# A change to a kernel

A Trainium2 kernel in Tile. Each change is traced through the code before it is run; then its result is given, and at the end why.

## The inputs

From the reference program:

~~~python
D_MODEL = 2048
BATCH = 1
SEQ = 256
DEPTH = 2
HEAD_DIM = 128
N_GROUPS = 4
HEADS_PER_GROUP = D_MODEL // (N_GROUPS * HEAD_DIM)
GROUP_WIDTH = HEADS_PER_GROUP * HEAD_DIM
DIFF_QK_DIM = HEAD_DIM // 2
Q_BLOCK = 128
MOBA_BLOCK = 256
MOBA_TOPK = 3
MOBA_Q_CHUNK = 32
ROPE_THETA = 10000.0
NORM_EPS = 1e-6
DIFF_SUBLN_EPS = 1e-5
FFN_HIDDEN = -(-8 * D_MODEL // (3 * 256)) * 256
SPLIT_SIZES = (GROUP_WIDTH, GROUP_WIDTH, GROUP_WIDTH, HEADS_PER_GROUP,
               GROUP_WIDTH, GROUP_WIDTH, GROUP_WIDTH,
               GROUP_WIDTH, GROUP_WIDTH, GROUP_WIDTH,
               GROUP_WIDTH, GROUP_WIDTH, GROUP_WIDTH)
IN_COLS = sum(SPLIT_SIZES)
kernel_name = 'hybrid_parallel_heads_fox_moba_diff_stickbreak'
_drawn_inputs = setup_inputs
def setup_inputs(seed: int = 0) -> dict:
    key = jax.random.key(seed)
    ks = jax.random.split(key, 16)
    f32 = jnp.float32
    def nrm(k, shape, scale):
        return jax.random.normal(k, shape, f32) * scale
    return {
        'x': nrm(ks[0], (BATCH, SEQ, D_MODEL), 1.0),
        'w_in': nrm(ks[1], (DEPTH, D_MODEL, IN_COLS), D_MODEL ** -0.5),
        'b_fgate': nrm(ks[2], (DEPTH, HEADS_PER_GROUP), 0.1),
        'w_out': nrm(ks[3], (DEPTH, D_MODEL, D_MODEL), D_MODEL ** -0.5),
        'diff_lq1': nrm(ks[4], (DEPTH, DIFF_QK_DIM), 0.1),
        'diff_lk1': nrm(ks[5], (DEPTH, DIFF_QK_DIM), 0.1),
        'diff_lq2': nrm(ks[6], (DEPTH, DIFF_QK_DIM), 0.1),
        'diff_lk2': nrm(ks[7], (DEPTH, DIFF_QK_DIM), 0.1),
        'diff_subln': 1.0 + nrm(ks[8], (DEPTH, HEAD_DIM), 0.02),
        'attn_norm': 1.0 + nrm(ks[9], (DEPTH, D_MODEL), 0.02),
        'w_gate': nrm(ks[10], (DEPTH, D_MODEL, FFN_HIDDEN), D_MODEL ** -0.5),
        'w_up': nrm(ks[11], (DEPTH, D_MODEL, FFN_HIDDEN), D_MODEL ** -0.5),
        'w_down': nrm(ks[12], (DEPTH, FFN_HIDDEN, D_MODEL), FFN_HIDDEN ** -0.5),
        'ffn_norm': 1.0 + nrm(ks[13], (DEPTH, D_MODEL), 0.02),
        'final_norm': 1.0 + nrm(ks[14], (D_MODEL,), 0.02),
    }
def setup_inputs(seed=0):
    import zlib
    import numpy as np
    out = dict(_drawn_inputs(seed))
    spreads = {}
    factors = {'b_fgate': 4.133, 'diff_subln': 5.739, 'ffn_norm': 3.142, 'final_norm': 2.795}
    for name, (base, spread) in spreads.items():
        noise = np.random.default_rng([zlib.crc32(name.encode()), seed]).standard_normal(out[name].shape)
        drawn = base * np.exp(spread * noise) if base else spread * noise
        out[name] = jnp.asarray(drawn.astype(out[name].dtype))
    for name, factor in factors.items():
        out[name] = (out[name] * factor).astype(out[name].dtype)
    return out
~~~

## The kernel

This version passes the check below. Parts that the changes do not touch are left out, as marked.

~~~python
import math
from collections import deque
from contextlib import ExitStack
import numpy as np
import concourse.bass as bass
import concourse.tile as tile
from concourse import mybir
from concourse._compat import with_exitstack
F32 = mybir.dt.float32
F32R = mybir.dt.float32r
BF16 = mybir.dt.bfloat16
AF = mybir.ActivationFunctionType
ALU = mybir.AluOpType
AX = mybir.AxisListType.X
PSUM = bass.MemoryType.PSUM
P = 128
# ... lines 17 to 22 stand in the diff
NJ = D // P
FFN = 5632
NF = FFN // P
NFP = NF // 2
EPS = 1e-6
SUB_EPS = 1e-5
NEG = -3.0e38
ORDER = ("diff", "moba", "fox", "sb")
COL0 = {"fox": 0, "moba": 3 * GW + NH, "diff": 6 * GW + NH, "sb": 9 * GW + NH}
FG0 = 3 * GW
HEAD0 = {"fox": 0, "moba": 4, "diff": 8, "sb": 12}
def pair_columns(name, which, hp):
    c0 = COL0[name] + (0 if which == "q" else GW) + hp * 2 * HD
# ... lines 36 to 44 left out
C_ID = 1024
C_ONE = C_ID + P
# ... lines 47 to 50 left out
C_NONE = C_NU + P
C_MQ = C_NONE + P
C_MK = C_MQ + P
C_ALL = C_MK + P
# ... lines 55 to 65 left out
    for at, m in ((C_ID, i == j), (C_ONE, i == i + 0 * j), (C_U, i > j), (C_TRI, i <= j), (C_SL, i < j)):
# ... lines 67 to 72 left out
V_GA, V_GF, V_WF, V_SUB, V_B, V_LAM = 0, 16, 32, 96, 97, 104
V_LAYER = V_LAM + 4 * 64
V_FIN = DEPTH * V_LAYER
V_ALL = V_FIN + 16
def lay_out(inp):
    x_t = np.ascontiguousarray(inp["x"][0].T.reshape(NJ, P, S).transpose(1, 0, 2))
    vec = np.zeros((P, V_ALL), np.float32)
    blocks = np.empty((sum(n for _, _, n in plan()), P, 1024), np.float32)
    at = 0
# ... lines 82 to 89 left out
    for l in range(DEPTH):
# ... lines 91 to 98 left out
        for kind, what, nb in plan():
# ... lines 100 to 103 left out
            elif kind == "v":
                c0 = COL0[what[1]] + 2 * GW
                put(inp["w_in"][l], every, slice(c0, c0 + GW), 512)
            elif kind == "out":
                order = np.concatenate([HEAD0[g] * P + np.arange(GW) for g in ORDER])
                put(inp["w_out"][l], order, np.arange(what[1] * 256, what[1] * 256 + 256), 256)
            elif kind == "ffn":
                c = slice(what[1] * 256, what[1] * 256 + 256)
                for kb in range(4):
                    rows = slice(kb * 512, kb * 512 + 512)
                    put(inp["w_gate"][l], rows, c, 256)
                    put(inp["w_up"][l], rows, c, 256)
            else:
                put(inp["w_down"][l], every, slice(what[1] * 256, what[1] * 256 + 256), 256)
    vec[:, V_FIN:V_FIN + 16] = inp["final_norm"].reshape(16, P).T
    return {"x_t": x_t, "vec": vec, "w": blocks, "consts": constants()}
def plan():
# ... lines 121 to 130 stand in the diff
    return out
@with_exitstack
def trunk(ctx: ExitStack, tc: tile.TileContext, x_t, vec, w, consts, y_t):
    nc = tc.nc
    V, A, G, T = nc.vector, nc.scalar, nc.gpsimd, nc.tensor
    cp = ctx.enter_context(tc.tile_pool(name="cp", bufs=1))
    big = ctx.enter_context(tc.tile_pool(name="big", bufs=1))
# ... lines 138 to 173 stand in the diff
    ident = cst(C_ID)
    id_bf = cp.tile([P, P], BF16, name="id_bf")
    mq_bf = cp.tile([P, P], BF16, name="mq_bf")
# ... lines 177 to 199 stand in the diff
        state["acc"] = tp.tile([P, S], F32, name="acc", tag="acc", bufs=1)
    def square_sum(j):
        if j == 0:
            A.activation(state["acc"], xs[0], AF.Square)
        else:
# ... lines 205 to 214 stand in the diff
        A.activation(t[:, 0, :n], t[:, 0, :n], AF.Exp, scale=-0.5)
        V.tensor_tensor(t[:, 1, :n], t[:, 0, :n], t[:, 0, :n], op=ALU.mult)
# ... lines 217 to 222 stand in the diff
        for t in range(2):
            T.matmul(pst[:, t:t + 1], acc[:, t * P:(t + 1) * P], cst(C_ONE, 1), start=t == 0, stop=t == 1)
        yield
        v = tp.tile([P, 2], F32, name="v", tag="nv")
# ... lines 227 to 239 stand in the diff
    def attn_norm_steps(l):
        yield from norm_steps()
        rbc = state["rbc"]
        rope = tp.tile([P, 4, S], F32, name="rope", tag="rope", bufs=1)
        for n in range(4):
            V.tensor_tensor(rope[:, n], con[:, n * S:(n + 1) * S], rbc, op=ALU.mult)
        state["rope"] = {"moba": (rope[:, 0], rope[:, 1]), "diff": (rope[:, 2], rope[:, 3])}
    block = 0
    def pair_product(src):
        nonlocal block
        out = ps.tile([P, 2, S], F32, name="pp", tag="mm")
        for kb in range(4):
            run_ahead(block)
            hi, lo = halves.pop(block)
            for kk in range(4):
                k = kb * 4 + kk
                xk = src[k]
                for c in range(2):
                    at = kk * 256 + c * P
                    T.matmul(out[:, c], hi[:, at:at + P], xk[:, S:], start=k == 0 and c == 0, stop=False)
                    T.matmul(out[:, c], lo[:, at:at + P], xk[:, :S], start=False, stop=False)
                    T.matmul(out[:, c], hi[:, at:at + P], xk[:, :S], start=False, stop=k == NJ - 1 and c == 1)
            block += 1
            tick()
        return out
    def v_product():
        nonlocal block
        outs = [ps.tile([P, GW], F32, name=f"pv{t}", tag="mm") for t in range(2)]
        for kb in range(8):
            run_ahead(block)
            hi, lo = halves.pop(block)
            for kk in range(2):
                k = kb * 2 + kk
                wh, wl = hi[:, kk * GW:(kk + 1) * GW], lo[:, kk * GW:(kk + 1) * GW]
                for t in range(2):
                    xhi, xlo = xh[k][:, t * P:(t + 1) * P], xh[k][:, S + t * P:S + (t + 1) * P]
                    T.matmul(outs[t], xlo, wh, start=k == 0, stop=False)
                    T.matmul(outs[t], xhi, wl, start=False, stop=False)
                    T.matmul(outs[t], xhi, wh, start=False, stop=k == NJ - 1)
# ... lines 279 to 285 stand in the diff
            for n in range(len(tags)):
                run_ahead(block)
                hi, lo = halves.pop(block)
                for kk in range(4):
                    k = kb * 4 + kk
# ... lines 291 to 298 stand in the diff
    heads = {}
    def tmp(n, shape, name):
        return big.tile(shape, F32, name=name, tag=f"t{n}")
    def rope_pair(name, out, hp, pp):
        cos, sin = state["rope"][name]
        mc = tp.tile([P, 2, S], F32, name="mc", tag="mc", bufs=1)
        ms = tp.tile([P, 2, S], F32, name="ms", tag="ms", bufs=1)
# ... lines 306 to 312 stand in the diff
            V.tensor_tensor(out[to:to + n, h], mc[r, 0], ms[r, 1], op=ALU.subtract)
            V.tensor_tensor(out[to + n:to + 2 * n, h], mc[r, 1], ms[r, 0], op=ALU.add)
    def plain_pair(out, hp, pp, scale):
        rbc = state["rbc"][:, None, :].to_broadcast([P, 2, S])
        if scale is None:
# ... lines 318 to 323 stand in the diff
        n = 4 // len(s0)
        for i, s in enumerate(s0):
            V.tensor_reduce(mx[:, n * i:n * i + n], s, axis=AX, op=ALU.max, negate=True)
        for i in range(2):
            V.tensor_reduce(mx[:, 4 + 2 * i:6 + 2 * i], s1[i], axis=AX, op=ALU.max, negate=True)
        if scale != 1.0:
            V.tensor_scalar(mx, mx, scale, None, op0=ALU.mult)
        yield
        sums = tp.tile([P, 8], F32, name="sums", tag="sums")
        for u in range(4):
            A.activation(p0[:, u], s0[u // n][:, u % n], AF.Exp, bias=mx[:, u:u + 1], scale=scale, accum_out=sums[:, u:u + 1])
# ... lines 335 to 340 left out
    def transpose_steps(p0, p1, units, t0, t1):
        a = ps.tile([P, 2, S], F32, name="pta", tag="at")
        b = ps.tile([P, 2, P], F32, name="ptb", tag="at")
        for i, u in enumerate(units):
            T.transpose(a[:, i, :P], p0[:, u], ident)
            T.transpose(a[:, i, P:], p1[:, u, :P], ident)
            T.transpose(b[:, i], p1[:, u, P:], ident)
        yield
        A.activation(t0, a, AF.Copy)
        V.tensor_copy(t1, b)
        yield
    def new_mixed(name, hp):
        i = HEAD0[name] // 2 + hp
        return big.tile([P, 2, 2 * S], F32R, name=f"mix{i}", tag=f"m{i}")
# ... lines 355 to 366 stand in the diff
                h = 2 * hp + i
                T.matmul(o[:, i], v[:, 0, h * P:(h + 1) * P], t0[:, h], start=i == 0, stop=False)
                T.matmul(o[:, i, P:], v[:, 1, h * P:(h + 1) * P], t1[:, h], start=False, stop=i == 1)
            m = new_mixed(name, hp)
            yield
            A.activation(m[:, :, :S], o, AF.Copy)
            V.tensor_tensor(m[:, :, S:], o, m[:, :, :S].bitcast(F32), op=ALU.subtract)
# ... lines 374 to 389 stand in the diff
            V.scalar_tensor_tensor(f[:, t], pf[:, t, :NH], state["rcol"][:, t:t + 1], vcol(l, V_B, NH),
                                   op0=ALU.mult, op1=ALU.add)
        A.activation(e, f, AF.Abs)
        A.activation(e, e, AF.Exp, scale=-1.0)
# ... lines 394 to 403 stand in the diff
        for h in range(NH):
            V.tensor_scalar(lm[0][:, 0, h], cst(C_ONE), ls[:, 0, h:h + 1], None, op0=ALU.mult)
            for t in range(2):
                V.tensor_scalar((lm[0][:, 1] if t == 0 else lm[1][:, 0])[:, h], cst(C_TRI), ls[:, t, h:h + 1], None,
                                op0=ALU.mult)
        yield
        s0 = ps.tile([P, NH, P], F32, name="s0", tag="at")
        for h in range(NH):
            T.matmul(s0[:, h], q[:, h, :P], k[:, h, :P], start=h == 0, stop=False)
            T.matmul(s0[:, h], lm[0][:, 1, h], cst(C_U), start=False, stop=False)
            T.matmul(s0[:, h], id_bf, mq_bf, start=False, stop=h == NH - 1)
        yield
        s1 = []
        for i in range(2):
            s = ps.tile([P, 2, S], F32, name=f"s1{i}", tag="at")
            for c in range(2):
                h = 2 * i + c
                T.matmul(s[:, c], q[:, h, P:], k[:, h], start=c == 0, stop=False)
                T.matmul(s[:, c, :P], lm[0][:, 0, h], cst(C_U), start=False, stop=False)
                T.matmul(s[:, c], lm[1][:, 0, h], cst(C_ONE, S), start=False, stop=False)
                T.matmul(s[:, c, P:], id_bf, mq_bf, start=False, stop=c == 1)
            s1.append(s)
# ... lines 426 to 447 stand in the diff
        for i in range(banks):
            s = ps.tile([P, n, P], F32, name=f"s0{i}", tag="at")
            for c in range(n):
                qu, ku = units[n * i + c]
                T.matmul(s[:, c], qu[:, :P], ku[:, :P], start=c == 0, stop=False)
            for c in range(n):
                T.matmul(s[:, c], id_bf, mq_bf, start=False, stop=c == n - 1)
            s0.append(s)
        yield
        for i in range(2):
            s = ps.tile([P, 2, S], F32, name=f"s1{i}", tag="at")
            for c in range(2):
                qu, ku = units[2 * i + c]
                T.matmul(s[:, c], qu[:, P:], ku, start=c == 0, stop=False)
            for c in range(2):
                T.matmul(s[:, c, P:], id_bf, mq_bf, start=False, stop=c == 1)
# ... lines 464 to 470 stand in the diff
            p0, p1 = tmp(7 + 2 * hp, [P, 4, P], f"p0{hp}"), tmp(6 + 2 * hp, [P, 4, S], f"p1{hp}")
            units = [(q[s * 64:(s + 1) * 64, h], k[s * 64:(s + 1) * 64, h]) for s in range(2) for h in (2 * hp, 2 * hp + 1)]
            scores = yield from score_steps(units, 2)
            rs = tp.tile([P, 8], F32, name="rs", tag="rs")
            yield from softmax_steps(scores, (HD // 2) ** -0.5, p0, p1, rs)
            second = rs.rearrange("p (t s h) -> p t s h", t=2, s=2)[:, :, 1]
            V.tensor_scalar(second, second, nlam, None, op0=ALU.mult)
            for i in range(2):
                for pt, o in ((p0, 0), (p1, 4)):
                    V.tensor_scalar(pt[:, i], pt[:, i], rs[:, o + i:o + i + 1], None, op0=ALU.mult)
                    V.scalar_tensor_tensor(pt[:, i], pt[:, 2 + i], rs[:, o + 2 + i:o + 3 + i], pt[:, i],
# ... lines 482 to 488 stand in the diff
        po = []
        for t in range(2):
            o = ps.tile([P, NH, P], F32, name=f"on{t}", tag="at")
            for h in range(NH):
                vh = [v[:, c, h * P:(h + 1) * P] for c in range(2)]
                T.matmul(o[:, h], t0[:, h, t * P:(t + 1) * P], vh[0], start=h == 0, stop=t == 0 and h == NH - 1)
                if t:
                    T.matmul(o[:, h], t1[:, h], vh[1], start=False, stop=h == NH - 1)
            po.append(o)
        yield
        for t in range(2):
            A.activation(sq[:, t], po[t], AF.Square)
            V.tensor_reduce(ss[:, t], sq[:, t], axis=AX, op=ALU.add)
# ... lines 502 to 506 left out
        for t in range(2):
            V.tensor_tensor(os_[:, t], po[t], ro[:, t, :, None].to_broadcast([P, NH, P]), op=ALU.mult)
        yield
        gs = state["gsub", l]
        for hp in range(2):
            o = ps.tile([P, 2, S], F32, name="ot", tag="at")
            for i in range(2):
                for t in range(2):
                    T.transpose(o[:, i, t * P:(t + 1) * P], os_[:, t, 2 * hp + i], ident)
            m = new_mixed("diff", hp)
            yield
            A.activation(m[:, :, :S], o, AF.Copy, scale=gs)
# ... lines 519 to 525 stand in the diff
        z0 = []
        for i in range(2):
            z = ps.tile([P, 2, S], F32, name=f"z{i}", tag="at")
            for c in range(2):
                h = 2 * i + c
                T.matmul(z[:, c], k[:, h, :P], q[:, h], start=c == 0, stop=c == 1)
            z0.append(z)
        z1 = ps.tile([P, 4, P], F32, name="z1", tag="at")
        for h in range(NH):
            T.matmul(z1[:, h], k[:, h, P:], q[:, h, P:], start=h == 0, stop=h == NH - 1)
        yield
        for i in range(2):
            A.activation(e0[:, 2 * i:2 * i + 2], z0[i], AF.Abs)
        A.activation(e1, z1, AF.Abs)
        yield
        A.activation(e0, e0, AF.Exp, scale=-1.0)
        A.activation(e1, e1, AF.Exp, scale=-1.0)
        yield
        A.activation(e0, e0, AF.Ln, bias=1.0)
        A.activation(e1, e1, AF.Ln, bias=1.0)
# ... lines 546 to 548 left out
        V.scalar_tensor_tensor(n1, z1, 0.0, e1, op0=ALU.max, op1=ALU.add)
        strict = cst(C_SL)[:, None, :].to_broadcast([P, NH, P])
        V.tensor_tensor(n0[:, :, :P], n0[:, :, :P], strict, op=ALU.mult)
        V.tensor_tensor(n1, n1, strict, op=ALU.mult)
        yield
        for i in range(2):
            T.matmul(z0[i], cst(C_NU), n0[:, 2 * i:2 * i + 2], start=False, stop=False, skip_group_check=True)
            T.matmul(z0[i][:, :, P:], cst(C_NONE), n1[:, 2 * i:2 * i + 2], start=False, stop=False, skip_group_check=True)
            for c in range(2):
                T.matmul(z0[i][:, c, :P], id_bf, mk_bf, start=False, stop=c == 1, skip_group_check=True)
        T.matmul(z1, cst(C_NU), n1, start=False, stop=False, skip_group_check=True)
        for h in range(NH):
            T.matmul(z1[:, h], id_bf, mk_bf, start=False, stop=h == NH - 1, skip_group_check=True)
        yield
        for i in range(2):
# ... lines 564 to 602 stand in the diff
        V.tensor_tensor(xs[j], t, po[:, :S], op=ALU.add)
# ... lines 604 to 685 stand in the diff
    nc = bacc.Bacc("TRN2", target_bir_lowering=False, num_devices=1)
    arrays = lay_out({k: np.asarray(v) for k, v in inputs.items()})
    args = [nc.dram_tensor(n, a.shape, F32, kind="ExternalInput").ap() for n, a in arrays.items()]
    y = nc.dram_tensor("y_t", (P, NJ, S), F32, kind="ExternalOutput").ap()
    with tile.TileContext(nc) as tc:
        trunk(tc, *args, y)
    r = run_bass_kernel_spmd(nc, [arrays], core_ids=[0])
    got = r.results[0]["y_t"]
    return np.ascontiguousarray(got.transpose(1, 0, 2).reshape(D, S).T)[None]
~~~

## The check

Each version is built for the chip and then run in the instruction-level simulator with its race detector on. The run must end, and the outputs must be finite and agree with the reference within bounds. A version can fail by a data race, a semaphore race, a deadlock, NaN or inf, wrong values, a read of memory that it has not written, or a refusal by the build. The simulator fills memory that was never written with NaN and refuses most reads of bytes that still belong to an earlier tile. Tile gives a tile its slot at its first write; tiles of one tag take their slots in the order in which the code first writes them, while other ready work may be reordered; a deadlock over slots is found when the kernel is built.

## Change 1, to the kernel above

~~~diff
--- before.py
+++ after.py
@@ -17,6 +17,7 @@
 D = 2048
 S = 256
 DEPTH = 2
+WARM = 12
 NH = 4
 HD = 128
 GW = NH * HD
@@ -121,10 +122,9 @@
     out = []
     for l in range(DEPTH):
         for g in ORDER:
-            for which in ("q", "k"):
-                for hp in range(2):
-                    out.append(("pair", (l, g, which, hp), 4))
-            out.append(("v", (l, g), 8))
+            pairs = [("pair", (l, g, which, hp), 4) for which in ("q", "k") for hp in range(2)]
+            v = [("v", (l, g), 8)]
+            out += v + pairs if g == ORDER[0] else pairs + v
         out += [("out", (l, c), 4) for c in range(8)]
         out += [("ffn", (l, c), 8) for c in range(NFP)]
         out += [("down", (l, c), 11) for c in range(8)]
@@ -138,36 +138,58 @@
     wp = ctx.enter_context(tc.tile_pool(name="wp", bufs=3))
     tp = ctx.enter_context(tc.tile_pool(name="tp", bufs=2))
     ps = ctx.enter_context(tc.tile_pool(name="ps", bufs=4, space=PSUM))
+    ctx.enter_context(tc.manual_schedule())
     n_blocks = sum(n for _, _, n in plan())
     raws, halves = {}, {}
     RAW, SPLIT = 4, 3
     def load(b):
         raws[b] = wp.tile([P, 1024], F32, name=f"raw{b}", tag="raw", bufs=RAW)
         nc.sync.dma_start(raws[b], w[b])
-    def split(b):
+    def split_parts(b, parts=1):
         raw = raws.pop(b)
         hi = wp.tile([P, 1024], F32R, name=f"hi{b}", tag="hi", bufs=SPLIT)
         lo = wp.tile([P, 1024], F32R, name=f"lo{b}", tag="lo", bufs=SPLIT)
-        A.activation(hi, raw, AF.Copy)
-        V.tensor_tensor(lo, raw, hi.bitcast(F32), op=ALU.subtract)
+        n = 1024 // parts
+        for i in range(parts):
+            c = slice(i * n, i * n + n)
+            A.activation(hi[:, c], raw[:, c], AF.Copy)
+            V.tensor_tensor(lo[:, c], raw[:, c], hi[:, c].bitcast(F32), op=ALU.subtract)
+            yield
         halves[b] = (hi, lo)
+    def split(b):
+        for _ in split_parts(b):
+            pass
     vecs = cp.tile([P, V_ALL], F32, name="vecs")
-    nc.scalar.dma_start(vecs, vec)
-    xs = [big.tile([P, S], F32, name=f"xs{j}", tag=f"xs{j}") for j in range(NJ)]
+    x_all = big.tile([P, NJ, S], F32, name="x_all")
+    xs = [x_all[:, j] for j in range(NJ)]
     con = cp.tile([P, C_ALL], F32, name="con")
-    for q in range(4):
-        for j in range(4 * q, 4 * q + 4):
-            nc.sync.dma_start(xs[j], x_t[:, j])
-        load(q)
-    nc.scalar.dma_start(con, consts)
-    loaded, done_split = 4, 0
+    nc.scalar.dma_start(vecs[:, :V_GF], vec[:, :V_GF])
+    beside = {b: [(x_all[:, 2 * b:2 * b + 2], x_t[:, 2 * b:2 * b + 2])] for b in range(1, NJ // 2)}
+    for b, (to, of, c0, c1) in enumerate([(con, consts, C_ID, C_ALL), (con, consts, 512, C_ID), (con, consts, 0, 512),
+                                          (vecs, vec, V_GF, V_ALL)]):
+        beside[NJ // 2 + b] = [(to[:, c0:c1], of[:, c0:c1])]
+    raws[0] = wp.tile([P, 1024], F32, name="raw0", tag="raw", bufs=RAW)
+    for j in range(2):
+        nc.sync.dma_start(xs[j], x_t[:, j])
+        nc.sync.dma_start(raws[0][:, j * 512:j * 512 + 512], w[0][:, j * 512:j * 512 + 512])
+    loaded, done_split = 1, 0
     def run_ahead(b):
         nonlocal loaded, done_split
         while done_split < min(b + SPLIT, n_blocks):
             while loaded < min(done_split + RAW, n_blocks):
+                for to, of in beside.get(loaded, ()):
+                    nc.sync.dma_start(to, of)
                 load(loaded)
                 loaded += 1
-            split(done_split)
+            if done_split < NJ // 2:
+                parts = split_parts(done_split, 1 if done_split else 2)
+                for j in range(2 * done_split, 2 * done_split + 2):
+                    halves_of_x(j, vcol(0, V_GA + j))
+                    next(parts, None)
+                for _ in parts:
+                    pass
+            else:
+                split(done_split)
             done_split += 1
     def cst(at, n=P):
         return con[:, at:at + n]
@@ -177,23 +199,21 @@
     mk_bf = cp.tile([P, P], BF16, name="mk_bf")
     def vcol(l, at, n=1):
         return vecs[:, l * V_LAYER + at:l * V_LAYER + at + n]
-    background = deque()
-    later = []
-    now = 0
-    def after(lag, fn):
-        later.append((now + lag, fn))
+    evacs, background, spare = deque(), deque(), deque()
+    def step(queue):
+        if queue:
+            try:
+                next(queue[0])
+            except StopIteration:
+                queue.popleft()
+                return step(queue)
     def tick():
-        nonlocal now
-        now += 1
-        if background:
-            try:
-                next(background[0])
-            except StopIteration:
-                background.popleft()
-        due = [f for t, f in later if t <= now]
-        later[:] = [(t, f) for t, f in later if t > now]
-        for f in due:
-            f()
+        step(evacs)
+        step(background)
+        step(spare)
+    def drain(queue):
+        while queue:
+            step(queue)
     xh = {}
     state = {}
     def new_norm():
@@ -205,10 +225,10 @@
             sq = tp.tile([P, S], F32, name="sq", tag="sq")
             A.activation(sq, xs[j], AF.Square)
             G.tensor_tensor(state["acc"], state["acc"], sq, op=ALU.add)
-    def halves_of_x(j, gain):
+    def halves_of_x(j, gain, E=V):
         xh[j] = big.tile([P, 2 * S], F32R, name=f"xh{j}", tag=f"xh{j}")
         A.activation(xh[j][:, :S], xs[j], AF.Copy, scale=gain)
-        V.scalar_tensor_tensor(xh[j][:, S:], xs[j], gain, xh[j][:, :S].bitcast(F32), op0=ALU.mult, op1=ALU.subtract)
+        E.scalar_tensor_tensor(xh[j][:, S:], xs[j], gain, xh[j][:, :S].bitcast(F32), op0=ALU.mult, op1=ALU.subtract)
     def inv_sqrt(out, v, n):
         t = tp.tile([P, 2, 8], F32, name="isq", tag="isq")
         A.activation(t[:, 0, :n], v, AF.Ln)
@@ -217,6 +237,13 @@
         V.tensor_tensor(t[:, 1, :n], t[:, 1, :n], v, op=ALU.mult)
         V.tensor_scalar(t[:, 1, :n], t[:, 1, :n], -0.5, 1.5, op0=ALU.mult, op1=ALU.add)
         V.tensor_tensor(out, t[:, 0, :n], t[:, 1, :n], op=ALU.mult)
+    def diag_product(cols):
+        diag = tp.tile([P, 2, P], F32, name="diag", tag="diag", bufs=1)
+        pbc = ps.tile([P, 512], F32, name="pbc", tag="at")
+        for t in range(2):
+            V.tensor_scalar(diag[:, t], ident, cols[:, t:t + 1], None, op0=ALU.mult)
+            T.matmul(pbc[:, t * P:(t + 1) * P], cst(C_ONE), diag[:, t], start=t == 0, stop=t == 1)
+        return pbc
     def norm_steps():
         acc = state["acc"]
         pst = ps.tile([P, 512], F32, name="pss", tag="at")
@@ -227,13 +254,8 @@
         V.tensor_scalar(v, pst[:, :2], 1.0 / D, EPS, op0=ALU.mult, op1=ALU.add)
         rcol = tp.tile([P, 2], F32, name="rcol", tag="rcol")
         inv_sqrt(rcol, v, 2)
-        diag = tp.tile([P, 2, P], F32, name="diag", tag="diag", bufs=1)
-        for t in range(2):
-            V.tensor_scalar(diag[:, t], ident, rcol[:, t:t + 1], None, op0=ALU.mult)
-        yield
-        pbc = ps.tile([P, 512], F32, name="pbc", tag="at")
-        for t in range(2):
-            T.matmul(pbc[:, t * P:(t + 1) * P], cst(C_ONE), diag[:, t], start=t == 0, stop=t == 1)
+        yield
+        pbc = diag_product(rcol)
         rbc = tp.tile([P, S], F32, name="rbc", tag="rbc", bufs=1)
         A.activation(rbc, pbc[:, :S], AF.Copy)
         state["rcol"], state["rbc"] = rcol, rbc
@@ -279,7 +301,7 @@
             block += 1
             tick()
         return outs
-    def product(sources, n_b, tags=("mm",)):
+    def product(sources, n_b, tags=("mm",), split_halves=True):
         nonlocal block
         outs = [[ps.tile([P, 2 * S], F32, name=f"po{c}", tag=t) for c in range(2)] for t in tags]
         for kb in range(n_b):
@@ -291,8 +313,15 @@
                     xk = sources(k)
                     for c in range(2):
                         at = kk * 256 + c * P
-                        T.matmul(outs[n][c], hi[:, at:at + P], xk, start=k == 0, stop=False)
-                        T.matmul(outs[n][c][:, S:], lo[:, at:at + P], xk[:, :S], start=False, stop=k == 4 * n_b - 1)
+                        end = k == 4 * n_b - 1
+                        if split_halves:
+                            T.matmul(outs[n][c], hi[:, at:at + P], xk, start=k == 0, stop=False)
+                            T.matmul(outs[n][c][:, S:], lo[:, at:at + P], xk[:, :S], start=False, stop=end)
+                        else:
+                            o = outs[n][c][:, :S]
+                            T.matmul(o, hi[:, at:at + P], xk[:, S:], start=k == 0, stop=False)
+                            T.matmul(o, lo[:, at:at + P], xk[:, :S], start=False, stop=False)
+                            T.matmul(o, hi[:, at:at + P], xk[:, :S], start=False, stop=end)
                 block += 1
                 tick()
         return outs
@@ -306,7 +335,10 @@
         V.tensor_tensor(mc, pp, cos[:, None, :].to_broadcast([P, 2, S]), op=ALU.mult)
         V.tensor_tensor(ms, pp, sin[:, None, :].to_broadcast([P, 2, S]), op=ALU.mult)
         n = 64 if name == "moba" else 32
+        yield
         for i in range(P // n):
+            if i * n == 64:
+                yield
             r = slice(i * n, (i + 1) * n)
             h = 2 * hp + i * n // 64
             to = 0 if name == "moba" else 64 * (i % 2)
@@ -318,6 +350,7 @@
             V.tensor_tensor(out[:, 2 * hp:2 * hp + 2], pp, rbc, op=ALU.mult)
         else:
             V.scalar_tensor_tensor(out[:, 2 * hp:2 * hp + 2], pp, scale, rbc, op0=ALU.mult, op1=ALU.mult)
+        yield
     def softmax_steps(scores, scale, p0, p1, rs, pair_scale=None):
         s0, s1 = scores
         mx = tp.tile([P, 8], F32, name="mx", tag="mx")
@@ -355,12 +388,12 @@
     def mixed_done(name, hp, t):
         for c in range(2):
             heads[HEAD0[name] + 2 * hp + c] = t[:, c]
-    def wait_for(v_of):
-        while not v_of:
-            yield
-        return v_of[0]
-    def pv_steps(name, t0, t1, v_of):
-        v = yield from wait_for(v_of)
+    def wait_for(ready):
+        while "v" not in ready:
+            yield
+        return ready["v"]
+    def pv_steps(name, t0, t1, ready):
+        v = yield from wait_for(ready)
         for hp in range(2):
             o = ps.tile([P, 2, S], F32, name="po", tag="at")
             for i in range(2):
@@ -374,16 +407,32 @@
             mixed_done(name, hp, m)
             yield
     def gate_steps(l):
+        while loaded < 16:
+            yield
+        acc = big.tile([P, NH, S], F32, name="gacc", tag="m6")
         wf = tp.tile([P, NJ, NH], F32, name="wf", tag="wf", bufs=1)
         V.tensor_tensor(wf, vcol(l, V_WF, 64).rearrange("p (j h) -> p j h", h=NH),
                         vcol(l, V_GA, 16)[:, :, None].to_broadcast([P, NJ, NH]), op=ALU.mult)
         yield
+        for j in range(NJ):
+            for h in range(NH):
+                if j == 0:
+                    V.tensor_scalar(acc[:, h], xs[j], wf[:, j, h:h + 1], None, op0=ALU.mult)
+                else:
+                    V.scalar_tensor_tensor(acc[:, h], xs[j], wf[:, j, h:h + 1], acc[:, h], op0=ALU.mult, op1=ALU.add)
+                if h % 2:
+                    yield
+        state["gate", l] = acc
+    def gate_end_steps(l):
+        while ("gate", l) not in state:
+            yield
+        acc = state["gate", l]
         pf = ps.tile([P, 2, 256], F32, name="pf", tag="at")
         for t in range(2):
-            for j in range(NJ):
-                T.matmul(pf[:, t, :NH], xs[j][:, t * P:(t + 1) * P], wf[:, j], start=t == 0 and j == 0,
-                         stop=t == 1 and j == NJ - 1)
-            yield
+            for h in range(NH):
+                T.matmul(pf[:, t, h:h + 1], acc[:, h, t * P:(t + 1) * P], cst(C_ONE, 1), start=t == 0 and h == 0,
+                         stop=t == 1 and h == NH - 1)
+        yield
         f = tp.tile([P, 2, NH], F32, name="f", tag="f", bufs=1)
         e = tp.tile([P, 2, NH], F32, name="e", tag="e", bufs=1)
         for t in range(2):
@@ -394,10 +443,9 @@
         A.activation(e, e, AF.Ln, bias=1.0)
         ls = tp.tile([P, 2, NH], F32, name="ls", tag="ls", bufs=1)
         V.scalar_tensor_tensor(ls, f, 0.0, e, op0=ALU.min, op1=ALU.subtract)
-        state["ls"] = ls
-        yield
-    def fox_steps(l, q, k, v_of):
-        ls = state["ls"]
+        return ls
+    def fox_steps(l, q, k, ready):
+        ls = yield from gate_end_steps(l)
         p0, p1 = tmp(7, [P, 4, P], "p0"), tmp(6, [P, 4, S], "p1")
         t0, t1 = tmp(10, [P, 4, S], "t0"), tmp(11, [P, 4, P], "t1")
         lm = [tmp(12 if i else 13, [P, 2 - i, NH, P], f"lm{i}") for i in range(2)]
@@ -426,22 +474,22 @@
             yield
         rs = tp.tile([P, 8], F32, name="rs", tag="rs")
         yield from softmax_steps(([s0], s1), 1.0, p0, p1, rs)
-        yield from finish_softmax("fox", p0, p1, rs, t0, t1, v_of)
-    def finish_softmax(name, p0, p1, rs, t0, t1, v_of):
+        yield from finish_softmax("fox", p0, p1, rs, t0, t1, ready)
+    def finish_softmax(name, p0, p1, rs, t0, t1, ready):
         for u in range(4):
             V.tensor_scalar(p0[:, u], p0[:, u], rs[:, u:u + 1], None, op0=ALU.mult)
             V.tensor_scalar(p1[:, u], p1[:, u], rs[:, 4 + u:5 + u], None, op0=ALU.mult)
         yield
         for hp in range(2):
             yield from transpose_steps(p0, p1, (2 * hp, 2 * hp + 1), t0[:, 2 * hp:2 * hp + 2], t1[:, 2 * hp:2 * hp + 2])
-        yield from pv_steps(name, t0, t1, v_of)
-    def moba_steps(l, q, k, v_of):
+        yield from pv_steps(name, t0, t1, ready)
+    def moba_steps(l, q, k, ready):
         p0, p1 = tmp(7, [P, 4, P], "p0"), tmp(6, [P, 4, S], "p1")
         t0, t1 = tmp(10, [P, 4, S], "t0"), tmp(11, [P, 4, P], "t1")
         scores = yield from score_steps([(q[:, h], k[:, h]) for h in range(NH)], 1)
         rs = tp.tile([P, 8], F32, name="rs", tag="rs")
         yield from softmax_steps(scores, HD ** -0.5, p0, p1, rs)
-        yield from finish_softmax("moba", p0, p1, rs, t0, t1, v_of)
+        yield from finish_softmax("moba", p0, p1, rs, t0, t1, ready)
     def score_steps(units, banks):
         n = 4 // banks
         s0, s1 = [], []
@@ -464,7 +512,7 @@
             s1.append(s)
         yield
         return s0, s1
-    def diff_steps(l, q, k, v_of):
+    def diff_steps(l, q, k, ready):
         t0, t1 = tmp(10, [P, 4, S], "t0"), tmp(11, [P, 4, P], "t1")
         nlam = state["nlam", l]
         for hp in range(2):
@@ -482,7 +530,7 @@
                                            op0=ALU.mult, op1=ALU.add)
             yield
             yield from transpose_steps(p0, p1, (0, 1), t0[:, 2 * hp:2 * hp + 2], t1[:, 2 * hp:2 * hp + 2])
-        v = yield from wait_for(v_of)
+        v = yield from wait_for(ready)
         os_ = tmp(12, [P, 2, NH, P], "os")
         sq = tmp(13, [P, 2, NH, P], "osq")
         ss = tp.tile([P, 2, NH], F32, name="ss", tag="ss")
@@ -519,7 +567,7 @@
             V.scalar_tensor_tensor(m[:, :, S:], o, gs, m[:, :, :S].bitcast(F32), op0=ALU.mult, op1=ALU.subtract)
             mixed_done("diff", hp, m)
             yield
-    def sb_steps(l, q, k, v_of):
+    def sb_steps(l, q, k, ready):
         e0, e1 = tmp(6, [P, 4, S], "e0"), tmp(7, [P, 4, P], "e1")
         n0, n1 = tmp(8, [P, 4, S], "n0"), tmp(9, [P, 4, P], "n1")
         t0, t1 = tmp(10, [P, 4, S], "t0"), tmp(11, [P, 4, P], "t1")
@@ -564,39 +612,84 @@
             A.activation(t0[:, 2 * i:2 * i + 2], z0[i], AF.Exp)
         A.activation(t1, z1, AF.Exp)
         yield
-        yield from pv_steps("sb", t0, t1, v_of)
+        yield from pv_steps("sb", t0, t1, ready)
     STEPS = {"fox": fox_steps, "moba": moba_steps, "diff": diff_steps, "sb": sb_steps}
-    def attention(l, first):
+    def setup_steps():
+        while loaded < 16:
+            yield
+        V.tensor_copy(id_bf, ident)
+        V.tensor_copy(mq_bf, cst(C_MQ))
+        V.tensor_copy(mk_bf, cst(C_MK))
+        yield
+        for l in range(DEPTH):
+            init = 0.8 - 0.6 * math.exp(-0.3 * l)
+            lv = vcol(l, V_LAM, 256).rearrange("p (a b d) -> p a b d", a=2, b=2)
+            pr = tp.tile([P, 2, 64], F32, name="pr", tag="pr", bufs=1)
+            V.tensor_tensor(pr, lv[:, :, 0], lv[:, :, 1], op=ALU.mult)
+            e = tp.tile([P, 2], F32, name="le", tag="le", bufs=1)
+            V.tensor_reduce(e, pr, axis=AX, op=ALU.add)
+            A.activation(e, e, AF.Exp)
+            nl = cp.tile([P, 1], F32, name=f"nlam{l}")
+            V.tensor_tensor(nl, e[:, 1:2], e[:, 0:1], op=ALU.subtract)
+            V.tensor_scalar(nl, nl, -init, None, op0=ALU.add)
+            state["nlam", l] = nl
+            gs = cp.tile([P, 1], F32, name=f"gsub{l}")
+            V.tensor_scalar(gs, vcol(l, V_SUB), 1.0 - init, None, op0=ALU.mult)
+            state["gsub", l] = gs
+            yield
+    def first_squares():
+        for j in range(NJ):
+            square_sum(j)
+            if j % 2:
+                yield
+    def attention(l):
+        if l == 0:
+            evacs.append(first_squares())
+        evacs.append(attn_norm_steps(l))
         for n, name in enumerate(ORDER):
             at = 3 * (n % 2)
             qk = {"q": tmp(at, [P, NH, S], "q"), "k": tmp(at + 1, [P, NH, S], "k")}
             vt = tmp(at + 2, [P, 2, GW], "v")
-            for which in ("q", "k"):
-                for hp in range(2):
-                    pp = pair_product(xh)
-                    out = qk[which]
-                    def evac(pp=pp, out=out, hp=hp, which=which):
+            ready = {}
+            def v_part():
+                outs = v_product()
+                if n:
+                    drain(evacs)
+                evacs.append(v_steps(vt, outs, ready))
+                if n:
+                    drain(evacs)
+            def pairs():
+                for which in ("q", "k"):
+                    for hp in range(2):
+                        pp = pair_product(xh)
                         if name in ("moba", "diff"):
-                            rope_pair(name, out, hp, pp)
+                            evacs.append(rope_pair(name, qk[which], hp, pp))
                         else:
-                            plain_pair(out, hp, pp, HD ** -0.5 if which == "q" else None)
-                    if n == 0 and which == "q":
-                        after(1 if hp else 3, evac)
-                        if hp == 0:
-                            background.appendleft(attn_norm_steps(l))
-                            background.append(gate_steps(l))
-                    else:
-                        evac()
-            v_of = []
-            background.append(STEPS[name](l, qk["q"], qk["k"], v_of))
-            outs = v_product()
-            for t in range(2):
-                A.activation(vt[:, t], outs[t], AF.Copy, scale=state["rcol"][:, t:t + 1])
-            v_of.append(vt)
-    def drain_background():
-        while background:
-            for _ in background.popleft():
-                pass
+                            evacs.append(plain_pair(qk[which], hp, pp, HD ** -0.5 if which == "q" else None))
+                evacs.append(mark(ready))
+            if n == 0:
+                if l == 0:
+                    background.append(setup_steps())
+                spare.append(gate_steps(l))
+                v_part()
+                pairs()
+                background.append(group_steps(l, name, qk, ready))
+            else:
+                pairs()
+                background.append(group_steps(l, name, qk, ready))
+                v_part()
+    def v_steps(vt, outs, ready):
+        for t in range(2):
+            A.activation(vt[:, t], outs[t], AF.Copy, scale=state["rcol"][:, t:t + 1])
+        ready["v"] = vt
+        yield
+    def mark(ready):
+        ready["qk"] = True
+        yield
+    def group_steps(l, name, qk, ready):
+        while "qk" not in ready:
+            yield
+        yield from STEPS[name](l, qk["q"], qk["k"], ready)
     def add_to_x(j, po, gain):
         t = tp.tile([P, S], F32, name="xt", tag="g")
         V.tensor_tensor(t, xs[j], po[:, S:], op=ALU.add)
@@ -604,82 +697,110 @@
         if gain is not None:
             halves_of_x(j, gain)
         square_sum(j)
+        if gain is None:
+            A.activation(xs[j], xs[j], AF.Copy, scale=vecs[:, V_FIN + j:V_FIN + j + 1])
+        yield
     def out_projection(l):
         order = [HEAD0[g] + h for g in ORDER for h in range(NH)]
         new_norm()
         def source(k):
             if order[k] not in heads:
-                drain_background()
+                drain(background)
             return heads[order[k]]
         for c in range(8):
             [po] = product(source, 4)
             for i in range(2):
                 j = 2 * c + i
-                add_to_x(j, po[i], vcol(l, V_GF + j))
+                evacs.append(add_to_x(j, po[i], vcol(l, V_GF + j)))
         heads.clear()
     def ffn(l):
         act = {}
+        def act_steps(c, gates, ups):
+            rbc = state["rbc"]
+            a = big.tile([P, 2, 2 * S], F32R, name=f"act{c}", tag=f"m{c}" if c < 8 else f"t{c - 8}")
+            for i in range(2):
+                g = tp.tile([P, S], F32, name="g", tag="g")
+                u = tp.tile([P, S], F32, name="u", tag="u")
+                for src, dst in ((gates[i], g), (ups[i], u)):
+                    A.activation(dst, src[:, S:], AF.Copy)
+                    V.tensor_tensor(dst, src[:, :S], dst, op=ALU.add)
+                    V.tensor_tensor(dst, dst, rbc, op=ALU.mult)
+                yield
+                A.activation(g, g, AF.Silu)
+                V.tensor_tensor(u, u, g, op=ALU.mult)
+                A.activation(a[:, i, :S], u, AF.Copy)
+                V.tensor_tensor(a[:, i, S:], u, a[:, i, :S].bitcast(F32), op=ALU.subtract)
+                act[2 * c + i] = a[:, i]
+                yield
+        def source(k):
+            if k not in act:
+                drain(evacs)
+            return act[k]
+        evacs.append(norm_steps())
         for c in range(NFP):
             gates, ups = product(lambda k: xh[k], 4, ("mm", "at"))
-            def evac(c=c, gates=gates, ups=ups):
-                rbc = state["rbc"]
-                a = big.tile([P, 2, 2 * S], F32R, name=f"act{c}", tag=f"m{c}" if c < 8 else f"t{c - 8}")
-                for i in range(2):
-                    g = tp.tile([P, S], F32, name="g", tag="g")
-                    u = tp.tile([P, S], F32, name="u", tag="u")
-                    for src, dst in ((gates[i], g), (ups[i], u)):
-                        A.activation(dst, src[:, S:], AF.Copy)
-                        V.tensor_tensor(dst, src[:, :S], dst, op=ALU.add)
-                        V.tensor_tensor(dst, dst, rbc, op=ALU.mult)
-                    A.activation(g, g, AF.Silu)
-                    V.tensor_tensor(u, u, g, op=ALU.mult)
-                    A.activation(a[:, i, :S], u, AF.Copy)
-                    V.tensor_tensor(a[:, i, S:], u, a[:, i, :S].bitcast(F32), op=ALU.subtract)
-                    act[2 * c + i] = a[:, i]
-            if c == 0:
-                background.append(norm_steps())
-                after(4, evac)
-            else:
-                evac()
+            evacs.append(act_steps(c, gates, ups))
         new_norm()
-        for c in range(8):
-            [po] = product(lambda k: act[k], 11)
+        last = l + 1 == DEPTH
+        for c in range(7 if last else 8):
+            if last and c == 6:
+                A.activation(tp.tile([P, 1], F32, name="pre", tag="pre", bufs=1), cst(C_ONE, 1), AF.Sqrt)
+            [po] = product(source, 11)
             for i in range(2):
                 j = 2 * c + i
-                add_to_x(j, po[i], vcol(l + 1, V_GA + j) if l + 1 < DEPTH else None)
-    V.tensor_copy(id_bf, ident)
-    V.tensor_copy(mq_bf, cst(C_MQ))
-    V.tensor_copy(mk_bf, cst(C_MK))
+                evacs.append(add_to_x(j, po[i], None if last else vcol(l + 1, V_GA + j)))
+        if last:
+            final_norm(product(source, 11, split_halves=False)[0])
+    def final_norm(po):
+        drain(evacs)
+        sums = ps.tile([P, 2], F32, name="sums_ps", tag="at")
+        def add(sq, first, last):
+            for t in range(2):
+                T.matmul(sums[:, t:t + 1], sq[:, t * P:(t + 1) * P], cst(C_ONE, 1), start=first and t == 0,
+                         stop=last and t == 1)
+        add(state["acc"], True, False)
+        for i in range(2):
+            j = NJ - 2 + i
+            V.tensor_tensor(xs[j], xs[j], po[i][:, :S], op=ALU.add)
+            sq = tp.tile([P, S], F32, name="sq", tag="sq")
+            A.activation(sq, xs[j], AF.Square)
+            add(sq, False, i == 1)
+        v = tp.tile([P, 2], F32, name="v", tag="nv")
+        V.tensor_scalar(v, sums, 1.0 / D, EPS, op0=ALU.mult, op1=ALU.add)
+        r = tp.tile([P, 2, 2], F32, name="rf", tag="rf", bufs=1)
+        A.activation(r[:, 0], v, AF.Sqrt)
+        for j in range(NJ - 2, NJ):
+            A.activation(xs[j], xs[j], AF.Copy, scale=vecs[:, V_FIN + j:V_FIN + j + 1])
+        V.reciprocal(r[:, 0], r[:, 0])
+        V.tensor_tensor(r[:, 1], r[:, 0], r[:, 0], op=ALU.mult)
+        V.scalar_tensor_tensor(r[:, 1], r[:, 1], -0.5, v, op0=ALU.mult, op1=ALU.mult)
+        V.scalar_tensor_tensor(r[:, 0], r[:, 1], 1.5, r[:, 0], op0=ALU.add, op1=ALU.mult)
+        pbc = diag_product(r[:, 0])
+        rbc = tp.tile([P, S], F32, name="rbc", tag="rbc", bufs=1)
+        A.activation(rbc, pbc[:, :S], AF.Copy)
+        at = 0
+        for n in (1, 1, 2, 2, 2, 2, 1, 1):
+            for j in range(at, at + n):
+                V.tensor_tensor(xs[j], xs[j], pbc[:, :S], op=ALU.mult)
+            nc.sync.dma_start(y_t[:, at:at + n], x_all[:, at:at + n])
+            at += n
+        for j in range(at, NJ, 2):
+            for i in range(2):
+                G.tensor_tensor(xs[j + i], xs[j + i], rbc, op=ALU.mult)
+            nc.scalar.dma_start(y_t[:, j:j + 2], x_all[:, j:j + 2])
+    zero = tp.tile([P, 2 * S], BF16, name="zero", tag="g")
+    pre = tp.tile([P, 1], F32, name="pre", tag="pre", bufs=1)
+    G.memset(pre, 0.0)
+    A.activation(pre, pre, AF.Copy)
+    V.memset(zero, 0.0)
+    pz = ps.tile([P, 2 * S], F32, name="pz", tag="at")
+    for n in range(WARM):
+        T.matmul(pz, zero[:, :P], zero, start=n == 0, stop=n == WARM - 1)
+    new_norm()
     for l in range(DEPTH):
-        init = 0.8 - 0.6 * math.exp(-0.3 * l)
-        lv = vcol(l, V_LAM, 256).rearrange("p (a b d) -> p a b d", a=2, b=2)
-        pr = tp.tile([P, 2, 64], F32, name="pr", tag="pr", bufs=1)
-        V.tensor_tensor(pr, lv[:, :, 0], lv[:, :, 1], op=ALU.mult)
-        e = tp.tile([P, 2], F32, name="le", tag="le", bufs=1)
-        V.tensor_reduce(e, pr, axis=AX, op=ALU.add)
-        A.activation(e, e, AF.Exp)
-        nl = cp.tile([P, 1], F32, name=f"nlam{l}")
-        V.tensor_tensor(nl, e[:, 1:2], e[:, 0:1], op=ALU.subtract)
-        V.tensor_scalar(nl, nl, -init, None, op0=ALU.add)
-        state["nlam", l] = nl
-        gs = cp.tile([P, 1], F32, name=f"gsub{l}")
-        V.tensor_scalar(gs, vcol(l, V_SUB), 1.0 - init, None, op0=ALU.mult)
-        state["gsub", l] = gs
-    new_norm()
-    for j in range(NJ):
-        halves_of_x(j, vcol(0, V_GA + j))
-        square_sum(j)
-    for l in range(DEPTH):
-        attention(l, l == 0)
+        attention(l)
         out_projection(l)
         ffn(l)
-    drain_background()
-    for _ in norm_steps():
-        pass
-    for j in range(NJ):
-        y = big.tile([P, S], F32, name=f"y{j}", tag=f"m{j % 8}")
-        V.scalar_tensor_tensor(y, xs[j], vecs[:, V_FIN + j:V_FIN + j + 1], state["rbc"], op0=ALU.mult, op1=ALU.mult)
-        nc.sync.dma_start(y_t[:, j], y)
 def kernel(**inputs):
     import concourse.bacc as bacc
     from concourse.bass_utils import run_bass_kernel_spmd
~~~

### Trace

1. The diff in order.
   - `WARM` is added.
   - `plan` puts "v" before the pairs for diff only.
   - `manual_schedule` is entered; `split_parts` is new.
   - `xs` become views of one `x_all`; `con` and `vecs` load in parts through `beside`.
   - `tick` steps three queues: `evacs`, `background`, `spare`.
   - `diag_product` is factored out, on PSUM tag "at".
   - `product` gains `split_halves`; `rope_pair` and `plain_pair` become generators.
   - `v_of` becomes `ready`.
   - The gate is summed on V into `gacc` (tag "m6"), with `gate_end_steps` inside fox.
   - `attention`, `add_to_x` and `ffn` go through `evacs`.
   - `final_norm` replaces the tail; warm matmuls go into `pz`.

2. Block order. `plan` emits `v + pairs` for `ORDER[0]`, and `attention` calls `v_part()` then `pairs()` when `n == 0`, in both layers; otherwise pairs then v. The last layer's down runs 7 products and one more in `final_norm`, 8 × 11 blocks as planned. The counts agree.

3. First loads. `loaded = 1`. `run_ahead(0)` with `done_split` 0 loads 1, 2, 3, each after its `beside` entry, so `xs[2..7]` are requested; `xs[0]` and `xs[1]` come earlier. `halves_of_x(0, vcol(0, 0))` reads `vecs` column 0, which the scalar DMA of `vecs[:, :16]` wrote. Splits 0, 1, 2 make `xh[0..5]`. Block 0 reads k = 0, 1. At block 5, split 7 makes `xh[14]` and `xh[15]`; block 7 reads them. `raw0` and the first hi/lo come in two 512-column halves that cover the tile.

4. Can constants be read before their DMA is issued? `con[C_ID:]` goes with load 8, reached when `done_split` is 5, at block 3; the rope columns go with loads 9 and 10. Ticks 1 to 8 run `first_squares`, two j each; tick 9 is the first `cst(C_ONE, 1)` read. `setup_steps` and `gate_steps` wait for `loaded < 16` to end, past load 11, which carries the rest of `vecs`. `mq_bf` and `nlam` precede diff in the same queue. Every read follows its writer.

5. Weight slots. Raw has 4: load ds+3 takes the slot of ds−1, already split. hi/lo have 3: split b+2 takes the slot of b−1, whose matmuls are already emitted. No wait points forward.

6. PSUM "mm", 4 slots, first group: `pv0`, `pv1` (blocks 0–7), pp at 8 and 12, then the third pp at 16 needs a pv slot. Queue: squares end at tick 8, norm takes about ticks 9–12, `v_steps` about tick 13, before block 16. Rope then takes three ticks against four per product, and reads its pp in the first. Later groups drain `evacs` after `v_product`, which holds two outs plus the last pp. Out-projection adds two per product, with two ticks of evacuation available in four. No slot is wanted before its reader is emitted.

7. "at", 4 slots, in `ffn`. Ups of c = 0 take two; norm takes `pss` and `pbc` around ticks 3–5, after `add_to_x` 14 and 15. Product c = 1 reuses what norm released; act 0 needs four of its eight ticks. In mid run act c finishes within product c+1. At c = 21, the down `source` drains `evacs` if `act[k]` is missing. `xh[14]` is remade at tick 1 and `xh[15]` at tick 2, while k = 14 is first used at kb = 3. Layer 1's `v_product` meets the same two remakes at ticks 1 and 2, before kb = 7. Fresh values are used.

8. Could a one-slot `t` tag be written while old reads are not yet emitted? Diff's q/k use t0/t1, and fox writes them again near tick 53. Diff's "qk" mark runs about tick 28, and diff's second score set needs roughly ten more steps, even allowing a few for the left-out yields. Diff's v (t2) is next written near tick 72, and diff ends near tick 50. Moba's q/k (t3/t4) are read around the low fifties and sb rewrites them near 77. The order closes with margin.

9. Could `drain(background)` spin for ever? It needs "qk", "v" and the gate. Before out-projection the sb `v_part` has drained `evacs`, which hold `mark` and `v_steps`. `gate_steps` takes about 34 ticks out of 96. All three conditions hold.

10. `gacc` on "m6": sb's `mix6` uses the tag, but fox's `gate_end_steps` reads `gacc` earlier in the background queue; layer 1's `gacc` comes after act 6 was consumed. Values: per-head sums over j, then a matmul with ones sums partitions. `pf` starts once in its bank and the other columns find clear bits, so they overwrite, as the Trainium skill's PSUM page describes. The gate reads `xs[14]` some thirty ticks in, after its update at tick 1.

11. Other carried tiles. `mc`/`ms` now live across yields, but `evacs` runs one generator at a time. `acc`, with one slot, is rewritten only after the earlier norm read it. `rbc` likewise, since every `act_steps` is emitted before the next norm.

12. `final_norm`. `drain` finishes j = 0..13, so `acc` is complete; j 14 and 15 are added, squared on A, then scaled on A, so the squares see unscaled values. The unsplit product adds three terms into 256 columns. `r` = 1/sqrt(v), then r·(1.5 − 0.5·v·r²) is a correct Newton step. Multiplied columns: 1+1+2+2+2+2+1+1 = 12 on V from PSUM, then 12..15 on G from `rbc` in SBUF, so G avoids PSUM. A and V both read `pbc`'s bank; the Trainium skill's PSUM page says such reads collide if simultaneous, and Tile orders same-bank pairs. Outputs 0..15 are all written.

13. Space. Sixteen `xs` tiles become one of equal size; `zero` fits tag "g" (1024 bytes); `gacc` fits "m6" (4096). Only `pre` and `rf` are new, tens of bytes. The total cannot be formed with small tiles left out, though it is not far below the limit. `pz` takes one "at" slot and is never read, so it releases after its last matmul.

14. Weighing: no step ended in a failure. The riskiest access is a fresh q/k write into t0 under fixed issue order; the tick count closes it, with mark at 28 against rewrite at 53. The remaining doubt is left-out yields and tight SBUF. The forecast is a pass.

Verdict before the run: it passes the check (chance of passing: 82 in 100).

### Result

The version passed the check.

## Why change 1 passed

A near version deadlocked:

~~~text
DeadlockException: Deadlock detected!
Tile pf_12135 (needed by I-12136, InstMatmult from kernel.py::430) is waiting for a slot of tag 'at' of pool 'ps' (bufs=4); all of that tag's slots are held by s00_12085, s01_12090, s10_12125, s11_12130.
Tile raw435_12232 (needed by I-12233, InstDMACopy from kernel.py::147) is waiting for a slot of tag 'raw' of pool 'wp' (bufs=4); all of that tag's slots are held by raw431_12051, raw432_12095, raw433_12145, raw434_12195.
If the tiles on a line above must be live at the same time, raise bufs= for their tag or give some of them another tag.
  line 811, in kernel: with tile.TileContext(nc) as tc:
~~~

From that version to this one:

~~~diff
--- before.py
+++ after.py
@@ -423,6 +423,9 @@
                 if h % 2:
                     yield
-        yield
-        yield
+        state["gate", l] = acc
+    def gate_end_steps(l):
+        while ("gate", l) not in state:
+            yield
+        acc = state["gate", l]
         pf = ps.tile([P, 2, 256], F32, name="pf", tag="at")
         for t in range(2):
@@ -441,10 +444,7 @@
         ls = tp.tile([P, 2, NH], F32, name="ls", tag="ls", bufs=1)
         V.scalar_tensor_tensor(ls, f, 0.0, e, op0=ALU.min, op1=ALU.subtract)
-        state["ls", l] = ls
-        yield
+        return ls
     def fox_steps(l, q, k, ready):
-        while ("ls", l) not in state:
-            yield
-        ls = state["ls", l]
+        ls = yield from gate_end_steps(l)
         p0, p1 = tmp(7, [P, 4, P], "p0"), tmp(6, [P, 4, S], "p1")
         t0, t1 = tmp(10, [P, 4, S], "t0"), tmp(11, [P, 4, P], "t1")
~~~

The easiest place to break was PSUM tag "at", which has four slots. In the near version `pf` was filled inside `gate_steps`, stepped from `spare` while `background` was inside another group.

The message names `s00`, `s01`, `s10`, `s11` as holders. Only diff's `score_steps(units, 2)` makes those four names: moba uses one `s0` bank, and fox names its tile `s0`. So one set of diff scores fills the tag, and `pf` asks for a fifth slot before the softmax that frees them. Waiting `raw435` fits layer 1: each layer has 96 + 32 + 176 + 88 = 392 blocks.

With `manual_schedule` the order presumably stands, going by its name. Likely, weight matmuls queue behind `pf`, splits then wait for hi/lo slots, and the scores' Exp waits behind them; the message does not print that chain.

Here `ls = yield from gate_end_steps(l)` puts `pf` in fox's own generator, which starts only after diff and moba have left `background`. `gate_steps` sums `acc` in SBUF in both versions, and here it takes no "at" slot. The deciding rule, from the message and code: under a fixed issue order, a tile needing a slot must not be ordered on its engine before work that the releases it depends on need.

On a chip. No chip run of this version is shown, and a pass in the simulator leaves that open.

The trace in hindsight. No step decided it. Step 7 walked "at" only in `ffn`, and step 10 checked `pf` for values and `gacc`, not for its slot beside diff's four score tiles. Step 14 called the t0 rewrite "the riskiest access".

Step 6, "norm takes about ticks 9–12, `v_steps` about tick 13": `norm_steps` has two yields, so norm takes 9–11 and `v_steps` runs in tick 11. Step 8, "mark runs about tick 28" (repeated in 14): the last rope starts at 25, ends at 27, and mark follows in that tick. Step 9's "about 34 ticks" for the gate fits layer 1 only: in layer 0 `while loaded < 16` holds `gate_steps` for ten ticks, so it ends at tick 44. These errors leave the order intact.

Step 8's end of diff and its moba reads rested on left-out yields. The pass settles the order they argue for, and that step 13's space suffices, for the build and simulator only; it does not show the tick numbers.

To carry over. When generators from several queues share a PSUM tag under a fixed issue order, count the slots live when each queue's first write lands, and check that one group's scores cannot fill the tag just before another queue takes a tile.
